# A change to a kernel

A Trainium2 kernel in raw Bass for eight cores. Each change is traced through the code before it is run; then its result is given, and at the end why.

## The reference

~~~python
import jax, jax.numpy as jnp
from jax import lax
import numpy as np
D_MODEL = 2048
BATCH = 4
SEQ = 2048
DEPTH = 1
D_MIX = D_MODEL
D_CONV = D_MIX // 2
D_MLSTM = D_MIX - D_CONV
N_MLSTM_HEADS = 4
DV_HEAD = D_MLSTM // N_MLSTM_HEADS
DQK_HEAD = DV_HEAD // 2
D_QK = N_MLSTM_HEADS * DQK_HEAD
CONV_WIDTH = 3
CHUNK = 64
D_FF = 5632
D_PLE = 256
EPS = 1e-6
D_IN_PROJ = 3 * D_CONV + 2 * D_QK + 2 * D_MLSTM + 2 * N_MLSTM_HEADS
kernel_name = "hymba_style_shortconv_mlstm_convffn_ple"
def rmsnorm(x, g):
    xf = x.astype(jnp.float32)
    y = xf * lax.rsqrt(jnp.mean(xf * xf, axis=-1, keepdims=True) + EPS)
    return (y * g.astype(jnp.float32)).astype(x.dtype)
def causal_dwconv3(u, w):
    S = u.shape[1]
    up = jnp.pad(u, ((0, 0), (CONV_WIDTH - 1, 0), (0, 0)))
    y = up[:, 0:S] * w[0]
    for j in range(1, CONV_WIDTH):
        y = y + up[:, j:j + S] * w[j]
    return y
def mlstm_chunkwise(q, k, v, ig, fg):
    Bn, H, S, dk = q.shape
    dv = v.shape[-1]
    nc = S // CHUNK
    def to_chunks(a):
        a = a.astype(jnp.float32).reshape((Bn, H, nc, CHUNK) + a.shape[3:])
        return jnp.moveaxis(a, 2, 0)
    logf = jax.nn.log_sigmoid(fg.astype(jnp.float32))
    logi = ig.astype(jnp.float32)
    xs = (to_chunks(q), to_chunks(k), to_chunks(v), to_chunks(logf), to_chunks(logi))
    causal = jnp.tril(jnp.ones((CHUNK, CHUNK), dtype=bool))
    def step(carry, xs_c):
        C, n, m = carry
        qb, kb, vb, lf, li = xs_c
        b = jnp.cumsum(lf, axis=-1)
        dlog = b[..., :, None] - b[..., None, :] + li[..., None, :]
        dlog = jnp.where(causal, dlog, -jnp.inf)
        inter = b + m[..., None]
        m_t = jnp.maximum(inter, jnp.max(dlog, axis=-1))
        dw = jnp.exp(dlog - m_t[..., None])
        a_inter = jnp.exp(inter - m_t)
        s = jnp.einsum('bhtd,bhsd->bhts', qb, kb) * dw
        num = (a_inter[..., None] * jnp.einsum('bhvd,bhtd->bhtv', C, qb)
               + jnp.einsum('bhts,bhsv->bhtv', s, vb))
        den = a_inter * jnp.einsum('bhd,bhtd->bht', n, qb) + jnp.sum(s, axis=-1)
        den = jnp.maximum(jnp.abs(den), jnp.exp(-m_t))
        h = num / den[..., None]
        b_tot = b[..., -1]
        wlog = b_tot[..., None] - b + li
        m_new = jnp.maximum(b_tot + m, jnp.max(wlog, axis=-1))
        a_prev = jnp.exp(b_tot + m - m_new)
        w = jnp.exp(wlog - m_new[..., None])
        C_new = a_prev[..., None, None] * C + jnp.einsum('bhs,bhsv,bhsd->bhvd', w, vb, kb)
        n_new = a_prev[..., None] * n + jnp.einsum('bhs,bhsd->bhd', w, kb)
        return (C_new, n_new, m_new), h
    init = (jnp.zeros((Bn, H, dv, dk), jnp.float32),
            jnp.zeros((Bn, H, dk), jnp.float32),
            jnp.zeros((Bn, H), jnp.float32))
    _, hs = lax.scan(step, init, xs)
    return jnp.moveaxis(hs, 0, 2).reshape(Bn, H, S, dv)
def hybrid_mixer(h, w_in, b_igate, b_fgate, short_conv_w, mh_norm_g, w_out):
    Bn, S, _ = h.shape
    proj = h @ w_in
    idx = np.cumsum([D_CONV, D_CONV, D_CONV, D_QK, D_QK, D_MLSTM, D_MLSTM, N_MLSTM_HEADS]).tolist()
    gb, gc, u, q, k, v, o, ig, fg = jnp.split(proj, idx, axis=-1)
    y_conv = gb * causal_dwconv3(gc * u, short_conv_w)
    def heads(a, d):
        return a.reshape(Bn, S, N_MLSTM_HEADS, d).transpose(0, 2, 1, 3)
    qh = heads(q, DQK_HEAD) * (DQK_HEAD ** -0.5)
    kh = heads(k, DQK_HEAD)
    vh = heads(v, DV_HEAD)
    igh = (ig.astype(jnp.float32) + b_igate.astype(jnp.float32)).transpose(0, 2, 1)
    fgh = (fg.astype(jnp.float32) + b_fgate.astype(jnp.float32)).transpose(0, 2, 1)
    hm = mlstm_chunkwise(qh, kh, vh, igh, fgh).transpose(0, 2, 1, 3)
    hm = hm * lax.rsqrt(jnp.mean(hm * hm, axis=-1, keepdims=True) + EPS)
    hm = hm.reshape(Bn, S, D_MLSTM) * mh_norm_g.astype(jnp.float32)
    y_m = (jax.nn.sigmoid(o.astype(jnp.float32)) * hm).astype(h.dtype)
    return jnp.concatenate([y_conv, y_m], axis=-1) @ w_out
def conv_ffn(h, w_up, ffn_conv_w, ffn_conv_b, w_down):
    up = causal_dwconv3(h @ w_up, ffn_conv_w) + ffn_conv_b
    g, u = jnp.split(up, 2, axis=-1)
    return (jax.nn.silu(g) * u) @ w_down
def setup_inputs(seed: int = 0) -> dict:
    key = jax.random.key(seed)
    ks = jax.random.split(key, 20)
    f32 = jnp.float32
    nrm = lambda k, shape, s: jax.random.normal(k, shape, f32) * s
    H = N_MLSTM_HEADS
    return {
        "x": nrm(ks[0], (BATCH, SEQ, D_MODEL), 1.0),
        "p": nrm(ks[1], (DEPTH, BATCH, SEQ, D_PLE), 1.0),
        "norm_mix_g": 1.0 + nrm(ks[2], (DEPTH, D_MODEL), 0.1),
        "w_in": nrm(ks[3], (DEPTH, D_MODEL, D_IN_PROJ), D_MODEL ** -0.5),
        "b_igate": nrm(ks[4], (DEPTH, H), 0.1) - 1.0,
        "b_fgate": nrm(ks[5], (DEPTH, H), 0.5) + 3.0,
        "short_conv_w": nrm(ks[6], (DEPTH, CONV_WIDTH, D_CONV), CONV_WIDTH ** -0.5),
        "mh_norm_g": 1.0 + nrm(ks[7], (DEPTH, D_MLSTM), 0.1),
        "w_out": nrm(ks[8], (DEPTH, D_MIX, D_MODEL), D_MIX ** -0.5),
        "norm_ffn_g": 1.0 + nrm(ks[9], (DEPTH, D_MODEL), 0.1),
        "w_up": nrm(ks[10], (DEPTH, D_MODEL, 2 * D_FF), D_MODEL ** -0.5),
        "ffn_conv_w": nrm(ks[11], (DEPTH, CONV_WIDTH, 2 * D_FF), CONV_WIDTH ** -0.5),
        "ffn_conv_b": nrm(ks[12], (DEPTH, 2 * D_FF), 0.01),
        "w_down": nrm(ks[13], (DEPTH, D_FF, D_MODEL), D_FF ** -0.5),
        "norm_ple_g": 1.0 + nrm(ks[14], (DEPTH, D_MODEL), 0.1),
        "w_ple_gate": nrm(ks[15], (DEPTH, D_MODEL, D_MODEL), D_MODEL ** -0.5),
        "w_ple_proj": nrm(ks[16], (DEPTH, D_PLE, D_MODEL), D_PLE ** -0.5),
        "final_norm_g": 1.0 + nrm(ks[17], (D_MODEL,), 0.1),
    }
def reference(x, p, norm_mix_g, w_in, b_igate, b_fgate, short_conv_w, mh_norm_g, w_out,
              norm_ffn_g, w_up, ffn_conv_w, ffn_conv_b, w_down, norm_ple_g, w_ple_gate,
              w_ple_proj, final_norm_g):
    for i in range(DEPTH):
        h = rmsnorm(x, norm_mix_g[i])
        x = x + hybrid_mixer(h, w_in[i], b_igate[i], b_fgate[i], short_conv_w[i],
                             mh_norm_g[i], w_out[i])
        h = rmsnorm(x, norm_ffn_g[i])
        x = x + conv_ffn(h, w_up[i], ffn_conv_w[i], ffn_conv_b[i], w_down[i])
        h = rmsnorm(x, norm_ple_g[i])
        gate = jax.nn.sigmoid((h @ w_ple_gate[i]).astype(jnp.float32)).astype(x.dtype)
        x = x + gate * (p[i] @ w_ple_proj[i])
    return rmsnorm(x, final_norm_g)
~~~

## The kernel

This version passes the check below. Parts that the changes do not touch are left out, as marked.

~~~python
import contextlib
import numpy as np
import concourse.bass as bass
import concourse.mybir as mybir
from concourse.bass_utils import run_bass_kernel_spmd
F32 = mybir.dt.float32
BF16 = mybir.dt.bfloat16
AF = mybir.ActivationFunctionType
ALU = mybir.AluOpType
EPS = 1e-6
NS = 4
N_DMA_SEMS = 8
C_G1, C_G2, C_G3, C_GF = 0, 16, 32, 48
C_SCW = 64
C_FCW = 88
C_FCB = 352
C_BIF = 440
C_GMH = 448
C_TRI = 1472
C_ONE = 1600
C_IDN = 1728
NCST = 1856
class Res:
    __slots__ = ("name", "writer", "readers", "rdma")
    def __init__(self, name):
        self.name = name
        self.writer = None
        self.readers = {}
        self.rdma = []
class Op:
    __slots__ = ("eng", "fn", "deps", "signal", "sem", "val", "is_dma")
    def __init__(self, eng, fn, is_dma):
        self.eng = eng
        self.fn = fn
        self.deps = []
        self.signal = False
        self.sem = None
        self.val = 0
        self.is_dma = is_dma
ENGS = ("pe", "act", "dve", "pool", "sp")
class Prog:
    def __init__(self, nc):
        self.nc = nc
        self.ops = {e: [] for e in ENGS}
    def op(self, eng, fn, reads=(), writes=(), dma=False):
        o = Op(eng, fn, dma)
        deps = []
        for r in reads:
            if r.writer is not None:
                deps.append(r.writer)
        for w in writes:
            if w.writer is not None:
                deps.append(w.writer)
            deps.extend(w.readers.values())
            deps.extend(w.rdma)
        seen = set()
        for d in deps:
            if id(d) in seen or d is o:
                continue
            seen.add(id(d))
            if d.eng == "pe" and eng == "pe" and not d.is_dma:
                continue
            d.signal = True
            o.deps.append(d)
        for r in reads:
            if dma:
                r.rdma.append(o)
            else:
                r.readers[eng] = o
        for w in writes:
            w.writer = o
            w.readers = {}
            w.rdma = []
        self.ops[eng].append(o)
        return o
    def alias(self, new, olds):
        for r in olds:
            for d in ([r.writer] if r.writer is not None else []) + list(r.readers.values()) + r.rdma:
                new.rdma.append(d)
    def emit(self):
        nc = self.nc
        with contextlib.ExitStack() as st:
            esem = {e: st.enter_context(nc.semaphore("s_" + e)) for e in ENGS}
            dsem = {e: [st.enter_context(nc.semaphore("d_%s%d" % (e, i))) for i in range(N_DMA_SEMS)]
# ... lines 85 to 98 left out
            def run(e, eng):
                seen = {}
                nd = 0
                for o in self.ops[e]:
                    waits = {}
                    for d in o.deps:
                        k = id(d.sem)
                        if k not in waits or waits[k][1] < d.val:
                            waits[k] = (d.sem, d.val)
                    if o.is_dma:
                        if nd >= N_DMA_SEMS:
                            k = id(o.sem)
                            v = o.val - 16
                            if k not in waits or waits[k][1] < v:
                                waits[k] = (o.sem, v)
                        nd += 1
# ... lines 115 to 125 left out
            def _(eng):
                run("pe", eng)
            @block.scalar
            def _(eng):
                run("act", eng)
            @block.vector
            def _(eng):
                run("dve", eng)
            @block.gpsimd
            def _(eng):
                run("pool", eng)
            @block.sync
            def _(eng):
                run("sp", eng)
def build_nc(debug=()):
    nc = bass.Bass("TRN2", target_bir_lowering=False)
    dt_in = lambda n, s: nc.dram_tensor(n, s, F32, kind="ExternalInput").ap()
# ... lines 143 to 153 left out
    outT = nc.dram_tensor("outT", [2048, 1024], F32, kind="ExternalOutput").ap()
    dbg_out = {}
    for name, shape in debug:
        dbg_out[name] = nc.dram_tensor("dbg_" + name, list(shape), F32, kind="ExternalOutput").ap()
    kview = lambda w: w.rearrange("(k p) n -> p k n", p=128)
    w_ppv, pTv, outTv = map(kview, (w_pp, pT, outT))
    blk = lambda wb, cb, kc=16: wb[cb].rearrange("p (k n) -> p k n", k=kc)
    slab_off = {}
    _o = 0
# ... lines 163 to 167 left out
    P = Prog(nc)
    sb = nc.alloc_sbuf_tensor
    cst = sb("cst_sb", [128, NCST], F32)
    cbf = sb("cbf", [128, 256], BF16)
    ones_bf = cbf[:, 0:128]
    ident_bf = cbf[:, 128:256]
    wsl = sb("wsl", [128, NS, 4096], BF16)
    hT = sb("hT", [128, 16, 1152], BF16)
    arena = sb("arena", [128, 16416], F32)
    yTt = sb("yT", [128, 16416], BF16)
    NE = 7296
    regE = sb("regE", [128, NE], F32)
    psA = nc.alloc_psum_tensor("psA", [128, 3, 512], F32)
    psB = nc.alloc_psum_tensor("psB", [128, 3, 512], F32)
    psC = nc.alloc_psum_tensor("psC", [128, 512], F32)
    psD = nc.alloc_psum_tensor("psD", [128, 1024], BF16)
# ... lines 184 to 191 left out
    def set_pools(tm, fm):
        pools["tm"] = tm
        pools["fm"] = fm
    Rcst = Res("cst")
    Rcbf = Res("cbf")
    RhT = [Res("hT%d" % k) for k in range(16)]
    ar_bf = arena[:, :].bitcast(BF16)
    slab = [arena[:, 0:4096].rearrange("p (k n) -> p k n", k=16),
            arena[:, 4096:8192].rearrange("p (k n) -> p k n", k=16)]
    Rslab = [Res("slab0"), Res("slab1")]
    slab_p = [arena[:, 2048 * i:2048 * (i + 1)].rearrange("p (k n) -> p k n", k=16) for i in range(4)]
    Rslab_p = [Res("slabp%d" % i) for i in range(4)]
    k_tm = ar_bf[:, 0:4608].rearrange("p (t n) -> p t n", t=9)
    vw = ar_bf[:, 4608:13824].rearrange("p (t h n) -> p t h n", t=9, h=4)
    kT = ar_bf[:, 13824:18432].rearrange("p (h n) -> p h n", h=4)
    qT = ar_bf[:, 18432:23040].rearrange("p (h n) -> p h n", h=4)
    og = ar_bf[:, 23040:32256].rearrange("p (t n) -> p t n", t=9)
    k_tm_p = ar_bf[:, 18432:22016].rearrange("p (t n) -> p t n", t=7)
    vw_p = ar_bf[:, 22016:29184].rearrange("p (t h n) -> p t h n", t=7, h=4)
    RqT = [Res("qT%d" % h) for h in range(4)]
    RkT = [Res("kT%d" % h) for h in range(4)]
    Rk_tm = [Res("k_tm%d" % t) for t in range(9)]
    Rvw = [Res("vw%d" % t) for t in range(9)]
    Rog = [Res("og%d" % t) for t in range(9)]
    Rk_tm_p = [Res("k_tm_p%d" % t) for t in range(7)]
    Rvw_p = [Res("vw_p%d" % t) for t in range(7)]
    resAB = Rk_tm + Rvw + RkT
    resC = RqT + Rog
    resCp = Rk_tm_p + Rvw_p
    xres = arena[:, 0:16416].rearrange("p (k n) -> p k n", k=16)
    Rxres = [Res("xres%d" % k) for k in range(16)]
    yT = yTt[:, :].rearrange("p (k n) -> p k n", k=16)
    RyT = [Res("yT%d" % k) for k in range(16)]
    hTp = yTt[:, 0:16 * 896].rearrange("p (k n) -> p k n", k=16)
    RhTp = [Res("hTp%d" % k) for k in range(16)]
    aT = yTt[:, 0:16 * 1024].rearrange("p (k n) -> p k n", k=16)
    RaT = [Res("aT%d" % k) for k in range(16)]
    ppw = yTt[:, 0:4096].rearrange("p (k n) -> p k n", k=2)
    Rppw = Res("ppw")
    pTb = yTt[:, 4096:6144].rearrange("p (k n) -> p k n", k=2)
    RpTb = Res("pTb")
    e_bf = regE[:, :].bitcast(BF16)
    E32 = regE[:, 0:1024].rearrange("p (h n) -> p h n", h=4)
    Cbf = e_bf[:, 2048:3072].rearrange("p (h n) -> p h n", h=4)
    Sm = e_bf[:, 3072:3584].rearrange("p (h n) -> p h n", h=4)
    ym = e_bf[:, 3584:4608]
    junk = regE[:, 2304:2560]
    so = [2560]
    def small(n):
        v = regE[:, so[0]:so[0] + n]
        so[0] += n
        return v
    class GateSet:
        def __init__(self, T, tag):
            self.T = T
            r3 = lambda v: v.rearrange("p (t n) -> p t n", t=T)
            self.gates = r3(small(8 * T))
            self.etmp = r3(small(4 * T))
            self.nlf = r3(small(4 * T))
            self.arg = r3(small(4 * T))
            self.wp = r3(small(4 * T))
            self.ebt = r3(small(4 * T))
            self.ebs = r3(small(4 * T))
            o = so[0]
            self.wpb = e_bf[:, 2 * o:2 * o + 4 * T].rearrange("p (t n) -> p t n", t=T)
            so[0] += 2 * T
            mk = lambda n: Res(n + tag)
            self.Rgates, self.Retmp, self.Rnlf, self.Rarg = mk("gates"), mk("etmp"), mk("nlf"), mk("arg")
            self.Rwp, self.Rwpb, self.Rebt, self.Rebs = mk("wp"), mk("wpb"), mk("ebt"), mk("ebs")
        def all_res(self):
            return [self.Rgates, self.Retmp, self.Rnlf, self.Rarg, self.Rwp, self.Rwpb, self.Rebt, self.Rebs]
    Gp = GateSet(7, "_p")
    Gx = GateSet(9, "_x")
# ... lines 265 to 269 left out
    Rrs_col = Res("rs_col")
    rs = small(512)
    assert so[0] <= 4100
    RE32 = [Res("E32_%d" % h) for h in range(4)]
# ... lines 274 to 276 left out
    Rsm = {n: Res(n) for n in "d1 d2 d3 rec cc ss t1 t2 lnr rr rowsc".split()}
    Rrs = Res("rs")
    mlstm_small_res = RE32 + RCbf + [RSm, Rym, Rjunk, REn, Rnbf, Rrs] + list(Rsm.values()) + Gp.all_res() + Gx.all_res()
    gcs = [regE[:, 4100:5129], regE[:, 5129:6158]]
# ... lines 281 to 289 left out
    Rupu = [Res("upu0"), Res("upu1")]
    rs2 = regE[:, 4140:5166]
    acc = regE[:, 5166:6192]
    tmpq = regE[:, 6192:7218]
    unr = [acc, tmpq]
    Rrs2 = Res("rs2"); Racc = Res("acc"); Rtmpq = Res("tmpq")
    Runr = [Res("unr0"), Res("unr1")]
    sgt = [regE[:, 0:512], regE[:, 512:1024]]
    ppt = [regE[:, 1024:1536], regE[:, 1536:2048]]
    Rsgt = [Res("sgt0"), Res("sgt1")]
    Rppt = [Res("ppt0"), Res("ppt1")]
    cs = lambda off, n=1: cst[:, off:off + n]
    triM = cst[:, C_TRI:C_TRI + 128]
    onesF = cst[:, C_ONE:C_ONE + 128]
# ... lines 304 to 306 left out
    def wget(i):
        while wstate["issued"] < min(i + NS, len(wq)):
            j = wstate["issued"]
            src, kc, ncol = wq[j]
            dst = wsl[:, j % NS, 0:kc * ncol].rearrange("p (k n) -> p k n", k=kc)
            o = P.op("pool", lambda e, dst=dst, src=src: e.dma_start(out=dst, in_=src),
                     writes=[Rslot[j % NS]], dma=True)
            if j < NS and wstate.get("gate") is not None:
                g = wstate["gate"]
                g.signal = True
                o.deps.append(g)
            wstate["issued"] += 1
        src, kc, ncol = wq[i]
        return wsl[:, i % NS, 0:kc * ncol].rearrange("p (k n) -> p k n", k=kc), Rslot[i % NS]
    tasks = []
    def task(src, kc, ncol, fn):
        tasks.append(("w", (src, kc, ncol), fn))
    def call(fn):
        tasks.append(("c", None, fn))
    def run_tasks():
        for t in tasks:
            if t[0] == "w":
                wq.append(t[1])
        n = 0
        for t in tasks:
            if t[0] == "w":
                slot, rs_ = wget(n)
                n += 1
                t[2](slot, rs_)
            else:
                t[2]()
    def tap(name, ap, reads):
        if name in dbg_out:
            P.op("pool", lambda e: e.dma_start(out=dbg_out[name], in_=ap), reads=reads, writes=[Res("dbg")], dma=True)
    def rstd_from_psum(ps_ap, out_rs, Rps, Rout, div):
        P.op("act", lambda e: e.activation(out=out_rs, in_=ps_ap, func=AF.Ln, bias=EPS, scale=1.0 / div),
             reads=[Rps], writes=[Rout])
        P.op("act", lambda e: e.activation(out=out_rs, in_=out_rs, func=AF.Exp, scale=-0.5),
             reads=[Rout], writes=[Rout])
    def norm_slab(c0, s, n, goff, dst, Rdst, W=256):
        w = min(W, n - s * W)
        if W == 256:
            sl = slab[s % 2][:, :, 0:w]
            Rs = Rslab[s % 2]
        else:
            sl = slab_p[s % 4][:, :, 0:w]
            Rs = Rslab_p[s % 4]
        so_, _w = slab_off[(c0, s)]
        assert _w == w
        o = P.op("sp", lambda e: e.dma_start(out=sl, in_=xsl[:, so_:so_ + 16 * w].rearrange("p (k n) -> p k n", k=16)),
# ... lines 357 to 378 left out
        Rs = Rslab_p[s % 4]
# ... lines 380 to 391 left out
    def prefix_rs():
        P.op("act", lambda e: e.activation(out=rs_col[:, 0:7], in_=psC[:, 64:71], func=AF.Ln, bias=EPS, scale=1.0 / 2048.0),
             reads=[RpsC], writes=[Rrs_col])
        P.op("act", lambda e: e.activation(out=rs_col[:, 0:7], in_=rs_col[:, 0:7], func=AF.Exp, scale=-0.5),
             reads=[Rrs_col], writes=[Rrs_col])
    def sumsq_hook(f, col0, w, first):
        if first:
            P.op("act", lambda e: e.activation(out=acc[:, 0:w], in_=xres[:, f, col0:col0 + w], func=AF.Square),
                 reads=[Rxres[f]], writes=[Racc])
        else:
            P.op("act", lambda e: e.activation(out=tmpq[:, 0:w], in_=xres[:, f, col0:col0 + w], func=AF.Square),
                 reads=[Rxres[f]], writes=[Rtmpq])
            P.op("dve", lambda e: e.tensor_tensor(out=acc[:, 0:w], in0=acc[:, 0:w], in1=tmpq[:, 0:w], op=ALU.add),
                 reads=[Racc, Rtmpq], writes=[Racc])
    def next_bank():
        tm = pools["tm"]
        b = tm[pools["tmi"] % len(tm)]
        pools["tmi"] += 1
        return b
    def next_group():
        fm = pools["fm"]
        g = fm[pools["fmi"] % len(fm)]
        pools["fmi"] += 1
        return g
    def tok_major_proj(slot, Rs, src, Rsrc, tile_list, ncol, evac):
        for t in tile_list:
            ps, Rp = next_bank()
            for k in range(16):
                P.op("pe", lambda e, k=k, t=t, ps=ps: e.matmul(ps[:, 0:ncol], lhsT=src[:, k, t * 128:(t + 1) * 128],
                                                                rhs=slot[:, k, 0:ncol], start=(k == 0), stop=(k == 15)),
                     reads=[Rsrc[k], Rs], writes=[Rp])
            evac(t, ps[:, 0:ncol], Rp)
    def feat_major_proj(slot, Rs, j, src, Rsrc, kc, col_slices, Rsrc_fn=None, k_outer=False):
        ps, Rb = next_group()
        if k_outer:
            order = [(si, k) for k in range(kc) for si in range(len(col_slices))]
        else:
            order = [(si, k) for si in range(len(col_slices)) for k in range(kc)]
        for si, k in order:
            c0, w = col_slices[si]
            rd = [Rs] + (Rsrc_fn(k, si) if Rsrc_fn is not None else [Rsrc[k]])
            P.op("pe", lambda e, k=k, si=si, c0=c0, w=w: e.matmul(
                ps[:, si, 0:w], lhsT=slot[:, k, j * 128:(j + 1) * 128], rhs=src[:, k, c0:c0 + w],
                start=(k == 0), stop=(k == kc - 1)),
                 reads=rd, writes=[Rb[si]])
        return ps, Rb
    def gate_math(G):
        T = G.T
# ... lines 440 to 458 left out
    def if_task(G, src, Rsrc, rsc=None):
        T = G.T
        def consume(slot, Rs):
            for t in range(T):
                for k in range(16):
                    P.op("pe", lambda e, k=k, t=t: e.matmul(psC[:, t * 8:t * 8 + 8], lhsT=src[:, k, t * 128:(t + 1) * 128],
                                                             rhs=slot[:, k, 0:8], start=(k == 0), stop=(k == 15)),
                         reads=[Rsrc[k], Rs], writes=[RpsC])
            pc = psC[:, 0:8 * T].rearrange("p (t n) -> p t n", t=T)
            bias_b = cst[:, C_BIF:C_BIF + 8].unsqueeze(1).broadcast_to([128, T, 8])
            if rsc is None:
                P.op("dve", lambda e: e.tensor_tensor(out=G.gates, in0=pc, in1=bias_b, op=ALU.add),
                     reads=[RpsC, Rcst], writes=[G.Rgates])
            else:
                P.op("dve", lambda e: e.tensor_tensor(out=G.gates, in0=pc, in1=rsc[:, 0:T].unsqueeze(2).broadcast_to([128, T, 8]), op=ALU.mult),
                     reads=[RpsC, Rrs_col], writes=[G.Rgates])
                P.op("dve", lambda e: e.tensor_tensor(out=G.gates, in0=G.gates, in1=bias_b, op=ALU.add),
                     reads=[G.Rgates, Rcst], writes=[G.Rgates])
            gate_math(G)
        task(w_if[:, :].rearrange("p (k n) -> p k n", k=16), 16, 8, consume)
    def v_task(G, src, Rsrc, vwb, Rvwb, h, rsc=None):
        def consume(slot, Rs):
            def evac(t, ps, Rp):
                if rsc is None:
                    P.op("dve", lambda e: e.tensor_scalar(out=vwb[:, t, h, :], in0=ps, scalar1=G.wp[:, t, h:h + 1], scalar2=None,
                                                          op0=ALU.mult), reads=[Rp, G.Rwp], writes=[Rvwb[t]])
                else:
                    P.op("dve", lambda e: e.tensor_scalar(out=vwb[:, t, h, :], in0=ps, scalar1=rsc[:, t:t + 1], scalar2=G.wp[:, t, h:h + 1],
                                                          op0=ALU.mult, op1=ALU.mult), reads=[Rp, G.Rwp, Rrs_col], writes=[Rvwb[t]])
            tok_major_proj(slot, Rs, src, Rsrc, range(G.T), 256, evac)
        task(blk(w_in_b, 16 + h), 16, 256, consume)
    qk_slices = [(0, 384), (384, 384), (768, 384)]
    def k_task(G, src, Rsrc, kb, Rkb, j, with_kT, rsc=None):
        def consume(slot, Rs):
            def evac(t, ps, Rp):
                if rsc is None:
                    P.op("act", lambda e: e.activation(out=kb[:, t, 256 * j:256 * (j + 1)], in_=ps, func=AF.Copy),
                         reads=[Rp], writes=[Rkb[t]])
                else:
                    P.op("act", lambda e: e.activation(out=kb[:, t, 256 * j:256 * (j + 1)], in_=ps, func=AF.Identity, scale=rsc[:, t:t + 1]),
                         reads=[Rp, Rrs_col], writes=[Rkb[t]])
            tok_major_proj(slot, Rs, src, Rsrc, range(G.T), 256, evac)
            if with_kT and j == 1:
                tb = [(psD[:, 0:512], RpsD), (psC[:, :].bitcast(BF16)[:, 0:512], RpsC)]
                for t in range(G.T):
                    pt, Rpt = tb[t % 2]
                    for h in range(4):
                        P.op("pe", lambda e, t=t, h=h, pt=pt: e.transpose(pt[:, h * 128:(h + 1) * 128], kb[:, t, h * 128:(h + 1) * 128], ident_bf),
                             reads=[Rkb[t], Rcbf], writes=[Rpt])
                    P.op("act", lambda e, t=t, pt=pt: e.activation(out=kT[:, :, t * 128:(t + 1) * 128],
                                                                   in_=pt.rearrange("p (h n) -> p h n", h=4), func=AF.Copy),
                         reads=[Rpt], writes=RkT)
        task(blk(w_in_b, 14 + j), 16, 256, consume)
    def q_task(j):
        def consume(slot, Rs):
            for jj in range(2):
                h = 2 * j + jj
                ps, Rb = feat_major_proj(slot, Rs, jj, hT, RhT, 16, qk_slices)
                P.op("act", lambda e, ps=ps, h=h: e.activation(out=qT[:, h, :].rearrange("p (s n) -> p s n", s=3),
                                                                in_=ps[:, :, 0:384], func=AF.Identity, scale=float(128 ** -0.5)),
                     reads=Rb, writes=[RqT[h]])
        task(blk(w_in_b, 12 + j), 16, 256, consume)
    def o_task(j):
        def consume(slot, Rs):
            def evac(t, ps, Rp):
                P.op("act", lambda e: e.activation(out=junk[:, 0:256], in_=ps, func=AF.Sigmoid), reads=[Rp], writes=[Rjunk])
                P.op("dve", lambda e: e.tensor_tensor(out=og[:, t, 256 * j:256 * (j + 1)], in0=junk[:, 0:256],
                                                      in1=cst[:, C_GMH + 256 * j:C_GMH + 256 * (j + 1)], op=ALU.mult),
                     reads=[Rjunk, Rcst], writes=[Rog[t]])
            tok_major_proj(slot, Rs, hT, RhT, range(9), 256, evac)
        task(blk(w_in_b, 20 + j), 16, 256, consume)
# ... lines 530 to 533 left out
    def prev_ebt(G, T):
        if T > 0:
            return G.ebt[:, T - 1, :], G.Rebt
        return Gp.ebt[:, 6, :], Gp.Rebt
    def mlstm_part1(G, T):
# ... lines 539 to 555 left out
        S = Rsm
# ... lines 557 to 618 left out
        ps, Rb = feat_major_proj(slot, Rs, j, hT, RhT, 16, gb_slices if kind == "gb" else cg_slices)
# ... lines 620 to 641 left out
    def conv_task(kind, b, split):
        st = {}
        col = {"gc": 4, "u": 8, "gb": 0}[kind] + b
        def consume(slot, Rs):
            st["slot"], st["Rs"] = slot, Rs
            conv_chunk(kind, b, 0, slot, Rs)
            if not split:
                conv_chunk(kind, b, 1, slot, Rs)
        task(blk(w_in_b, col), 16, 256, consume)
        if split:
            return lambda: conv_chunk(kind, b, 1, st["slot"], st["Rs"])
        return None
    def setup():
        P.op("sp", lambda e: e.dma_start(out=cst[:, :], in_=cst_d[:, :]), writes=[Rcst], dma=True)
        P.op("dve", lambda e: e.tensor_copy(out=cbf[:, 0:128], in_=cst[:, C_ONE:C_ONE + 128]), reads=[Rcst], writes=[Rcbf])
        P.op("dve", lambda e: e.tensor_copy(out=cbf[:, 128:256], in_=cst[:, C_IDN:C_IDN + 128]), reads=[Rcst], writes=[Rcbf])
    call(setup)
    for s in range(7):
        call(lambda s=s: prefix_slab(s))
    call(prefix_rs)
    def ext_norm_alias():
        for r in Rslab:
            P.alias(r, Rslab_p)
# ... lines 665 to 674 left out
    def phase_c_begin():
        for r in resAB:
            P.alias(r, Rslab)
        set_pools(banksB, [(psB, RpsB)])
# ... lines 679 to 682 left out
    for h in range(4):
        call(sweep[1 + h])
        v_task(Gx, hT, RhT, vw, Rvw, h)
    for j in range(2):
        call(sweep[5 + j])
        k_task(Gx, hT, RhT, k_tm, Rk_tm, j, True)
    def phase_d_begin():
        for r in resC:
            P.alias(r, resCp)
        set_pools(banksA + banksB, [(psA, RpsA), (psB, RpsB)])
    call(phase_d_begin)
    for j in range(2):
        q_task(j)
    for j in range(4):
        o_task(j)
    def phase_e_begin():
        for r in conv_res:
            P.alias(r, [Rsqd])
        for r in RyT:
            P.alias(r, RhTp)
        set_pools(banksB, [(psB, RpsB)])
    call(phase_e_begin)
    conv_list = []
    for b in range(4):
        conv_list += [("gc", b), ("u", b), ("gb", b)]
    ci = 0
    for T in range(9):
        call(lambda T=T: mlstm_part1(Gx, T))
        second = conv_task(conv_list[ci][0], conv_list[ci][1], True); ci += 1
        if T < 8:
            call(lambda T=T: mlstm_update(Gx, T, k_tm, Rk_tm, vw, Rvw, True))
        call(lambda T=T: mlstm_transposes(T))
        call(second)
        if T < 3:
            conv_task(conv_list[ci][0], conv_list[ci][1], False); ci += 1
    assert ci == 12
    call(lambda: tap("yT", yTt[:, 0:16416], RyT))
    def xreload():
        set_pools(banksA + banksB, [(psA, RpsA), (psB, RpsB)])
        for k in range(16):
            P.alias(Rxres[k], resAB + resC + Rslab)
        for k4 in range(4):
            P.op("sp", lambda e, k4=k4: e.dma_start(out=xres[:, 4 * k4:4 * k4 + 4, :],
                                                    in_=xr[:, 4104 * k4:4104 * (k4 + 1)].rearrange("p (k n) -> p k n", k=4)),
                 writes=Rxres[4 * k4:4 * k4 + 4], dma=True)
        for r in (Racc, Rtmpq, Rrs2):
            P.alias(r, conv_res + mlstm_small_res)
    call(xreload)
    x_slices = [(342 * s, 342) for s in range(3)]
    own_slices = [(0, 512), (512, 512)]
    three = lambda v: v.rearrange("p (s n) -> p s n", s=3)
    two = lambda v: v.rearrange("p (s n) -> p s n", s=2)
    Rrs2s = [Res("rs2s%d" % si) for si in range(3)]
    Rtl = Res("tbl")
    def table_preload():
        P.op("act", lambda e: e.activation(out=regE[:, 4110:4111], in_=cst[:, C_ONE:C_ONE + 1], func=AF.Ln), reads=[Rcst], writes=[Rtl])
    def pre_scale(f, col0, w, goff):
        P.op("act", lambda e: e.activation(out=hT[:, f, 0:w], in_=xres[:, f, col0:col0 + w], func=AF.Identity, scale=cs(goff + f)),
             reads=[Rxres[f], Rcst], writes=[RhT[f]])
    def sumsq_finish(slices, Rout):
        for si, (s0, w) in enumerate(slices):
            P.op("pe", lambda e, s0=s0, w=w: e.matmul(psC[:, 0:w], lhsT=onesF, rhs=acc[:, s0:s0 + w], start=True, stop=True),
                 reads=[Racc, Rcst], writes=[RpsC])
            rstd_from_psum(psC[:, 0:w], rs2[:, s0:s0 + w], RpsC, Rout[si], 2048.0)
    def wout_task(b):
        def consume(slot, Rs):
            if b == 0:
                table_preload()
            for j in range(2):
                f = 2 * b + j
                ps, Rb = feat_major_proj(slot, Rs, j, yT, RyT, 16, x_slices)
                P.op("dve", lambda e, ps=ps, f=f: e.tensor_tensor(out=three(xres[:, f, :]), in0=ps[:, :, 0:342],
                                                                  in1=three(xres[:, f, :]), op=ALU.add),
                     reads=Rb + [Rxres[f]], writes=[Rxres[f]])
                pre_scale(f, 0, 1026, C_G2)
                sumsq_hook(f, 0, 1026, f == 0)
        task(blk(w_out_b, b), 16, 256, consume)
    for b in range(8):
        wout_task(b)
    def ffn_begin():
        tap("x1", arena[:, 0:16416], Rxres)
        for si in range(3):
            P.alias(Rrs2s[si], [Rrs2])
        for r in RaT:
            P.alias(r, RyT)
        for r in Rupg + Rupu:
            P.alias(r, conv_res + mlstm_small_res)
    call(ffn_begin)
    groups = [(0, 16), (16, 16), (32, 12)]
    ust = {"n": 0}
    def conv_evac(ps, Rb, dst, Rdst, cidx):
        w0, w1, w2 = (cs(C_FCW + 3 * cidx + i) for i in range(3))
        u = unr[ust["n"] % 2]
        Ru = Runr[ust["n"] % 2]
        if ust["n"] == 0:
            sumsq_finish(x_slices, Rrs2s)
            P.alias(Runr[0], [Racc])
            P.alias(Runr[1], [Rtmpq])
        ust["n"] += 1
        P.op("dve", lambda e: e.tensor_tensor(out=three(u), in0=ps[:, :, 0:342], in1=three(rs2), op=ALU.mult),
             reads=Rb + Rrs2s, writes=[Ru])
        P.op("act", lambda e: e.activation(out=dst, in_=u[:, 2:1026], func=AF.Identity, bias=cs(C_FCB + cidx), scale=w2),
             reads=[Ru, Rcst], writes=[Rdst])
        P.op("dve", lambda e: e.scalar_tensor_tensor(out=dst, in0=u[:, 1:1025], scalar=w1, in1=dst, op0=ALU.mult, op1=ALU.add),
             reads=[Ru, Rdst, Rcst], writes=[Rdst])
        P.op("dve", lambda e: e.scalar_tensor_tensor(out=dst, in0=u[:, 0:1024], scalar=w0, in1=dst, op0=ALU.mult, op1=ALU.add),
             reads=[Ru, Rdst, Rcst], writes=[Rdst])
    def ffg_task(jj):
        def consume(slot, Rs):
            for j in range(2):
                c = 2 * jj + j
                ps, Rb = feat_major_proj(slot, Rs, j, hT, RhT, 16, x_slices)
                conv_evac(ps, Rb, upg[j], Rupg[j], c)
                P.op("act", lambda e, j=j: e.activation(out=upg[j], in_=upg[j], func=AF.Silu),
                     reads=[Rupg[j]], writes=[Rupg[j]])
        task(blk(w_up_b, jj), 16, 256, consume)
    def ffu_task(jj, g0):
        def consume(slot, Rs):
            for j in range(2):
                c = 2 * jj + j
                ps, Rb = feat_major_proj(slot, Rs, j, hT, RhT, 16, x_slices)
                conv_evac(ps, Rb, upu[j], Rupu[j], 44 + c)
                P.op("dve", lambda e, j=j, c=c: e.tensor_tensor(out=aT[:, c - g0, :], in0=upg[j], in1=upu[j], op=ALU.mult),
                     reads=[Rupg[j], Rupu[j]], writes=[RaT[c - g0]])
        task(blk(w_up_b, 22 + jj), 16, 256, consume)
    def wdown_task(g0, gn, cb, last):
        def consume(slot, Rs):
            if last and cb == 0:
                table_preload()
                P.alias(Racc, Runr)
                P.alias(Rtmpq, Runr)
            for j in range(2):
                f = 2 * cb + j
                ps, Rb = feat_major_proj(slot, Rs, j, aT, RaT[0:gn], gn, own_slices, k_outer=(cb == 0 and j == 0))
                P.op("dve", lambda e, ps=ps, f=f: e.tensor_tensor(out=two(xres[:, f, 2:1026]), in0=ps[:, 0:2, 0:512],
                                                                  in1=two(xres[:, f, 2:1026]), op=ALU.add),
                     reads=Rb[0:2] + [Rxres[f]], writes=[Rxres[f]])
                if last:
                    pre_scale(f, 2, 1024, C_G3)
                    sumsq_hook(f, 2, 1024, f == 0)
        task(blk(w_down_b, cb, 44)[:, g0:g0 + gn, :], gn, 256, consume)
    for gi, (g0, gn) in enumerate(groups):
        for jj in range(g0 // 2, (g0 + gn) // 2):
            ffg_task(jj)
            ffu_task(jj, g0)
        for cb in range(8):
            wdown_task(g0, gn, cb, gi == len(groups) - 1)
    Rx2 = [[Res("x2_%d_%d" % (f, sl_)) for sl_ in range(2)] for f in range(16)]
    Racc2 = [Res("acc2_0"), Res("acc2_1")]
    Rrs3 = [Res("rs3_0"), Res("rs3_1")]
    Rrsf = [Res("rsf_0"), Res("rsf_1")]
    def ple_begin():
        tap("x2", arena[:, 0:16416], Rxres)
        P.alias(Rppw, RaT)
        P.alias(RpTb, RaT)
        P.op("pool", lambda e: e.dma_start(out=ppw, in_=w_ppv[:, :, :]), writes=[Rppw], dma=True)
        P.op("pool", lambda e: e.dma_start(out=pTb, in_=pTv[:, :, :]), writes=[RpTb], dma=True)
        for r in Rsgt + Rppt:
            P.alias(r, Rupg + Rupu)
        for f in range(16):
            for sl_ in range(2):
                P.alias(Rx2[f][sl_], [Rxres[f]])
        for sl_ in range(2):
            P.alias(Rrs3[sl_], Rrs2s)
    call(ple_begin)
    pairs = [((psA[:, 0, :], RpsA[0]), (psA[:, 1, :], RpsA[1])),
             ((psA[:, 2, :], RpsA[2]), (psB[:, 0, :], RpsB[0])),
             ((psB[:, 1, :], RpsB[1]), (psB[:, 2, :], RpsB[2]))]
    pr = {"i": 0}
    def pg_task(b, s):
        def consume(slot, Rs):
            for j in range(2):
                f = 2 * b + j
                (pg_, Rg), (pp_, Rp) = pairs[pr["i"] % 3]
                bi = pr["i"] % 2
                pr["i"] += 1
                xs = xres[:, f, 2 + 512 * s:2 + 512 * (s + 1)]
                for k in range(16):
                    P.op("pe", lambda e, k=k, pg_=pg_, j=j: e.matmul(pg_[:, 0:512], lhsT=slot[:, k, j * 128:(j + 1) * 128],
                                                                     rhs=hT[:, k, 512 * s:512 * (s + 1)], start=(k == 0), stop=(k == 15)),
                         reads=[Rs, RhT[k]], writes=[Rg])
                for k in range(2):
                    P.op("pe", lambda e, k=k, pp_=pp_, f=f: e.matmul(pp_[:, 0:512], lhsT=ppw[:, k, f * 128:(f + 1) * 128],
                                                                     rhs=pTb[:, k, 512 * s:512 * (s + 1)], start=(k == 0), stop=(k == 1)),
                         reads=[Rppw, RpTb], writes=[Rp])
                if pr["i"] == 1:
                    sumsq_finish(own_slices, Rrs3)
                    for sl_ in range(2):
                        P.alias(Racc2[sl_], [Racc])
                P.op("dve", lambda e, pg_=pg_, bi=bi: e.tensor_tensor(out=sgt[bi], in0=pg_[:, 0:512], in1=rs2[:, 512 * s:512 * (s + 1)], op=ALU.mult),
                     reads=[Rg, Rrs3[s]], writes=[Rsgt[bi]])
                P.op("act", lambda e, bi=bi: e.activation(out=sgt[bi], in_=sgt[bi], func=AF.Sigmoid), reads=[Rsgt[bi]], writes=[Rsgt[bi]])
                P.op("dve", lambda e, pp_=pp_, bi=bi: e.tensor_tensor(out=ppt[bi], in0=pp_[:, 0:512], in1=sgt[bi], op=ALU.mult),
                     reads=[Rp, Rsgt[bi]], writes=[Rppt[bi]])
                P.op("dve", lambda e, bi=bi, xs=xs: e.tensor_tensor(out=xs, in0=xs, in1=ppt[bi], op=ALU.add),
                     reads=[Rppt[bi], Rx2[f][s]], writes=[Rx2[f][s]])
                a_ = acc[:, 512 * s:512 * (s + 1)]
                if f == 0:
                    P.op("act", lambda e, xs=xs, a_=a_: e.activation(out=a_, in_=xs, func=AF.Square), reads=[Rx2[f][s]], writes=[Racc2[s]])
                else:
                    P.op("act", lambda e, xs=xs: e.activation(out=tmpq[:, 0:512], in_=xs, func=AF.Square), reads=[Rx2[f][s]], writes=[Rtmpq])
                    P.op("dve", lambda e, a_=a_: e.tensor_tensor(out=a_, in0=a_, in1=tmpq[:, 0:512], op=ALU.add),
                         reads=[Racc2[s], Rtmpq], writes=[Racc2[s]])
        task(blk(w_pg_b, b), 16, 256, consume)
    def final_rs(s):
        P.op("pe", lambda e: e.matmul(psC[:, 0:512], lhsT=onesF, rhs=acc[:, 512 * s:512 * (s + 1)], start=True, stop=True),
             reads=[Racc2[s], Rcst], writes=[RpsC])
        P.alias(Rrsf[s], [Rrs3[s]])
        rstd_from_psum(psC[:, 0:512], rs2[:, 512 * s:512 * (s + 1)], RpsC, Rrsf[s], 2048.0)
    def final_ops(s, ks):
        for k in ks:
            xs = xres[:, k, 2 + 512 * s:2 + 512 * (s + 1)]
            P.op("dve", lambda e, k=k, xs=xs: e.scalar_tensor_tensor(out=xs, in0=xs, scalar=cs(C_GF + k), in1=rs2[:, 512 * s:512 * (s + 1)],
                                                                      op0=ALU.mult, op1=ALU.mult),
                 reads=[Rx2[k][s], Rrsf[s], Rcst], writes=[Rx2[k][s]])
            P.op("sp", lambda e, k=k, xs=xs: e.dma_start(out=outTv[:, k, 512 * s:512 * (s + 1)], in_=xs),
                 reads=[Rx2[k][s]], writes=[Res("o")], dma=True)
    for b in range(8):
        pg_task(b, 0)
    early = [[], [0, 1], [2, 3], [4, 5], [6, 7], [8, 9], [10, 11, 12], [13, 14, 15]]
    for b in range(8):
        pg_task(b, 1)
        if b == 0:
            call(lambda: final_rs(0))
        call(lambda b=b: final_ops(0, early[b]))
    call(table_preload)
    call(lambda: final_rs(1))
    call(lambda: final_ops(1, range(16)))
    def finish():
        Rfin = Res("fin")
        for o in P.ops["sp"]:
            if o.is_dma:
                Rfin.rdma.append(o)
        P.op("sp", lambda e: e.nop(), writes=[Rfin])
    call(finish)
    run_tasks()
    P.emit()
    return nc
def _consts(norm_mix_g, norm_ffn_g, norm_ple_g, final_norm_g, short_conv_w, ffn_conv_w, ffn_conv_b,
            b_igate, b_fgate, mh_norm_g):
    c = np.zeros((128, NCST), np.float32)
    pc = lambda v: np.ascontiguousarray(np.asarray(v, np.float32).reshape(-1, 128).T)
    c[:, C_G1:C_G1 + 16] = pc(norm_mix_g)
    c[:, C_G2:C_G2 + 16] = pc(norm_ffn_g)
    c[:, C_G3:C_G3 + 16] = pc(norm_ple_g)
    c[:, C_GF:C_GF + 16] = pc(final_norm_g)
    scw = np.asarray(short_conv_w, np.float32).reshape(3, 8, 128)
    c[:, C_SCW:C_SCW + 24] = scw.transpose(2, 1, 0).reshape(128, 24)
    fcw = np.asarray(ffn_conv_w, np.float32).reshape(3, 88, 128)
    c[:, C_FCW:C_FCW + 264] = fcw.transpose(2, 1, 0).reshape(128, 264)
    c[:, C_FCB:C_FCB + 88] = pc(ffn_conv_b)
    c[:, C_BIF:C_BIF + 4] = np.asarray(b_igate, np.float32).reshape(1, 4)
    c[:, C_BIF + 4:C_BIF + 8] = np.asarray(b_fgate, np.float32).reshape(1, 4)
    c[:, C_GMH:C_GMH + 1024] = np.asarray(mh_norm_g, np.float32).reshape(1, 1024)
    c[:, C_TRI:C_TRI + 128] = np.triu(np.ones((128, 128), np.float32))
    c[:, C_ONE:C_ONE + 128] = 1.0
    c[:, C_IDN:C_IDN + 128] = np.eye(128, dtype=np.float32)
    return c
def make_in_maps(x, p, norm_mix_g, w_in, b_igate, b_fgate, short_conv_w, mh_norm_g, w_out,
                 norm_ffn_g, w_up, ffn_conv_w, ffn_conv_b, w_down, norm_ple_g, w_pg, w_pp, final_norm_g):
    x = np.asarray(x, np.float32)
# ... lines 944 to 946 left out
    def blocked(w, nb):
        w = np.asarray(w, np.float32)
        kc = w.shape[0] // 128
        return np.ascontiguousarray(w.reshape(kc, 128, nb, 256).transpose(2, 1, 0, 3)).reshape(nb, 128, kc * 256)
    w_in0 = np.asarray(w_in[0], np.float32)
    shared = {
# ... lines 953 to 962 left out
    for c in range(8):
# ... lines 964 to 972 left out
        for (c0_, n_, W_) in ((0, 896, 128), (896, 1152, 256)):
            for s_ in range((n_ + W_ - 1) // W_):
                w_ = min(W_, n_ - W_ * s_)
                a0 = c0_ + W_ * s_
                parts.append(x4[:, :, a0:a0 + w_].transpose(1, 0, 2).reshape(128, 16 * w_))
        m["xsl"] = np.ascontiguousarray(np.concatenate(parts, axis=1))
        m["xr"] = np.ascontiguousarray(x4[:, :, 1022:2048].transpose(1, 0, 2)).reshape(128, 16 * 1026)
        m["pT"] = pT
        maps.append(m)
    return maps
def kernel(x, p, norm_mix_g, w_in, b_igate, b_fgate, short_conv_w, mh_norm_g, w_out,
           norm_ffn_g, w_up, ffn_conv_w, ffn_conv_b, w_down, norm_ple_g, w_ple_gate,
# ... lines 985 to 991 left out
    for c in range(8):
        b, half = c // 2, c % 2
        out[b, half * 1024:(half + 1) * 1024, :] = res.results[c]["outT"].T
    return out
~~~

## The check

Each version is built for the chip and then run in the instruction-level simulator with its race detector on. The run must end, and the outputs must be finite and agree with the reference within bounds. A version can fail by a data race, a semaphore race, a deadlock, NaN or inf, wrong values, a read of memory that it has not written, or a refusal by the build. The simulator fills memory that was never written with NaN and refuses most reads of bytes that still belong to an earlier tile.

## Change 1, to the kernel above

~~~diff
--- before.py
+++ after.py
@@ -226,9 +226,9 @@
     RhTp = [Res("hTp%d" % k) for k in range(16)]
     aT = yTt[:, 0:16 * 1024].rearrange("p (k n) -> p k n", k=16)
     RaT = [Res("aT%d" % k) for k in range(16)]
-    ppw = yTt[:, 0:4096].rearrange("p (k n) -> p k n", k=2)
+    ppw = yTt[:, 12288:16384].rearrange("p (k n) -> p k n", k=2)
     Rppw = Res("ppw")
-    pTb = yTt[:, 4096:6144].rearrange("p (k n) -> p k n", k=2)
+    pTb = sb("pTb", [128, 2048], BF16)[:, :].rearrange("p (k n) -> p k n", k=2)
     RpTb = Res("pTb")
     e_bf = regE[:, :].bitcast(BF16)
     E32 = regE[:, 0:1024].rearrange("p (h n) -> p h n", h=4)
@@ -805,26 +805,46 @@
                 P.op("dve", lambda e, j=j, c=c: e.tensor_tensor(out=aT[:, c - g0, :], in0=upg[j], in1=upu[j], op=ALU.mult),
                      reads=[Rupg[j], Rupu[j]], writes=[RaT[c - g0]])
         task(blk(w_up_b, 22 + jj), 16, 256, consume)
+    def wdown_evac(f, ps, Rb, last):
+        P.op("dve", lambda e: e.tensor_tensor(out=two(xres[:, f, 2:1026]), in0=ps[:, 0:2, 0:512],
+                                              in1=two(xres[:, f, 2:1026]), op=ALU.add),
+             reads=Rb[0:2] + [Rxres[f]], writes=[Rxres[f]])
+        if last:
+            pre_scale(f, 2, 1024, C_G3)
+            sumsq_hook(f, 2, 1024, f == 0)
     def wdown_task(g0, gn, cb, last):
         def consume(slot, Rs):
             if last and cb == 0:
                 table_preload()
                 P.alias(Racc, Runr)
                 P.alias(Rtmpq, Runr)
-            for j in range(2):
-                f = 2 * cb + j
-                ps, Rb = feat_major_proj(slot, Rs, j, aT, RaT[0:gn], gn, own_slices, k_outer=(cb == 0 and j == 0))
-                P.op("dve", lambda e, ps=ps, f=f: e.tensor_tensor(out=two(xres[:, f, 2:1026]), in0=ps[:, 0:2, 0:512],
-                                                                  in1=two(xres[:, f, 2:1026]), op=ALU.add),
-                     reads=Rb[0:2] + [Rxres[f]], writes=[Rxres[f]])
-                if last:
-                    pre_scale(f, 2, 1024, C_G3)
-                    sumsq_hook(f, 2, 1024, f == 0)
+            if cb == 0:
+                grp = [next_group(), next_group()]
+                for k in range(gn):
+                    for j in range(2):
+                        for si, (c0, w) in enumerate(own_slices):
+                            P.op("pe", lambda e, k=k, j=j, si=si, c0=c0, w=w: e.matmul(
+                                grp[j][0][:, si, 0:w], lhsT=slot[:, k, j * 128:(j + 1) * 128], rhs=aT[:, k, c0:c0 + w],
+                                start=(k == 0), stop=(k == gn - 1)),
+                                 reads=[Rs, RaT[k]], writes=[grp[j][1][si]])
+                for j in range(2):
+                    wdown_evac(j, grp[j][0], grp[j][1], last)
+            else:
+                for j in range(2):
+                    f = 2 * cb + j
+                    ps, Rb = feat_major_proj(slot, Rs, j, aT, RaT[0:gn], gn, own_slices)
+                    wdown_evac(f, ps, Rb, last)
         task(blk(w_down_b, cb, 44)[:, g0:g0 + gn, :], gn, 256, consume)
+    def ple_loads():
+        P.alias(Rppw, RaT[12:16])
+        P.op("pool", lambda e: e.dma_start(out=ppw, in_=w_ppv[:, :, :]), writes=[Rppw], dma=True)
+        P.op("pool", lambda e: e.dma_start(out=pTb, in_=pTv[:, :, :]), writes=[RpTb], dma=True)
     for gi, (g0, gn) in enumerate(groups):
         for jj in range(g0 // 2, (g0 + gn) // 2):
             ffg_task(jj)
             ffu_task(jj, g0)
+        if gi == len(groups) - 1:
+            call(ple_loads)
         for cb in range(8):
             wdown_task(g0, gn, cb, gi == len(groups) - 1)
     Rx2 = [[Res("x2_%d_%d" % (f, sl_)) for sl_ in range(2)] for f in range(16)]
@@ -833,10 +853,6 @@
     Rrsf = [Res("rsf_0"), Res("rsf_1")]
     def ple_begin():
         tap("x2", arena[:, 0:16416], Rxres)
-        P.alias(Rppw, RaT)
-        P.alias(RpTb, RaT)
-        P.op("pool", lambda e: e.dma_start(out=ppw, in_=w_ppv[:, :, :]), writes=[Rppw], dma=True)
-        P.op("pool", lambda e: e.dma_start(out=pTb, in_=pTv[:, :, :]), writes=[RpTb], dma=True)
         for r in Rsgt + Rppt:
             P.alias(r, Rupg + Rupu)
         for f in range(16):
@@ -849,6 +865,25 @@
              ((psA[:, 2, :], RpsA[2]), (psB[:, 0, :], RpsB[0])),
              ((psB[:, 1, :], RpsB[1]), (psB[:, 2, :], RpsB[2]))]
     pr = {"i": 0}
+    tq = [tmpq[:, 0:512], tmpq[:, 512:1024]]
+    Rtq = [Res("tq0"), Res("tq1")]
+    late = []
+    def ple_rest():
+        if not late:
+            return
+        f, s, bi, pp_, Rp = late.pop()
+        xs = xres[:, f, 2 + 512 * s:2 + 512 * (s + 1)]
+        P.op("dve", lambda e: e.tensor_tensor(out=ppt[bi], in0=pp_[:, 0:512], in1=sgt[bi], op=ALU.mult),
+             reads=[Rp, Rsgt[bi]], writes=[Rppt[bi]])
+        P.op("dve", lambda e: e.tensor_tensor(out=xs, in0=xs, in1=ppt[bi], op=ALU.add),
+             reads=[Rppt[bi], Rx2[f][s]], writes=[Rx2[f][s]])
+        a_ = acc[:, 512 * s:512 * (s + 1)]
+        if f == 0:
+            P.op("act", lambda e: e.activation(out=a_, in_=xs, func=AF.Square), reads=[Rx2[f][s]], writes=[Racc2[s]])
+        else:
+            P.op("act", lambda e: e.activation(out=tq[bi], in_=xs, func=AF.Square), reads=[Rx2[f][s]], writes=[Rtq[bi]])
+            P.op("pool", lambda e: e.tensor_tensor(out=a_, in0=a_, in1=tq[bi], op=ALU.add),
+                 reads=[Racc2[s], Rtq[bi]], writes=[Racc2[s]])
     def pg_task(b, s):
         def consume(slot, Rs):
             for j in range(2):
@@ -856,7 +891,6 @@
                 (pg_, Rg), (pp_, Rp) = pairs[pr["i"] % 3]
                 bi = pr["i"] % 2
                 pr["i"] += 1
-                xs = xres[:, f, 2 + 512 * s:2 + 512 * (s + 1)]
                 for k in range(16):
                     P.op("pe", lambda e, k=k, pg_=pg_, j=j: e.matmul(pg_[:, 0:512], lhsT=slot[:, k, j * 128:(j + 1) * 128],
                                                                      rhs=hT[:, k, 512 * s:512 * (s + 1)], start=(k == 0), stop=(k == 15)),
@@ -869,45 +903,49 @@
                     sumsq_finish(own_slices, Rrs3)
                     for sl_ in range(2):
                         P.alias(Racc2[sl_], [Racc])
+                        P.alias(Rtq[sl_], [Rtmpq])
                 P.op("dve", lambda e, pg_=pg_, bi=bi: e.tensor_tensor(out=sgt[bi], in0=pg_[:, 0:512], in1=rs2[:, 512 * s:512 * (s + 1)], op=ALU.mult),
                      reads=[Rg, Rrs3[s]], writes=[Rsgt[bi]])
                 P.op("act", lambda e, bi=bi: e.activation(out=sgt[bi], in_=sgt[bi], func=AF.Sigmoid), reads=[Rsgt[bi]], writes=[Rsgt[bi]])
-                P.op("dve", lambda e, pp_=pp_, bi=bi: e.tensor_tensor(out=ppt[bi], in0=pp_[:, 0:512], in1=sgt[bi], op=ALU.mult),
-                     reads=[Rp, Rsgt[bi]], writes=[Rppt[bi]])
-                P.op("dve", lambda e, bi=bi, xs=xs: e.tensor_tensor(out=xs, in0=xs, in1=ppt[bi], op=ALU.add),
-                     reads=[Rppt[bi], Rx2[f][s]], writes=[Rx2[f][s]])
-                a_ = acc[:, 512 * s:512 * (s + 1)]
-                if f == 0:
-                    P.op("act", lambda e, xs=xs, a_=a_: e.activation(out=a_, in_=xs, func=AF.Square), reads=[Rx2[f][s]], writes=[Racc2[s]])
-                else:
-                    P.op("act", lambda e, xs=xs: e.activation(out=tmpq[:, 0:512], in_=xs, func=AF.Square), reads=[Rx2[f][s]], writes=[Rtmpq])
-                    P.op("dve", lambda e, a_=a_: e.tensor_tensor(out=a_, in0=a_, in1=tmpq[:, 0:512], op=ALU.add),
-                         reads=[Racc2[s], Rtmpq], writes=[Racc2[s]])
+                if pr['i'] == 1:
+                    tap('sg', sgt[0], [Rsgt[0]])
+                    tap('rs', rs2[:, 0:1024], Rrs3)
+                    tap('x2q', xres[:, 0, 2:1026], [Rxres[0]])
+                ple_rest()
+                if pr['i']==2:
+                    tap('pp', ppt[0], [Rppt[0]])
+                    tap('x3', xres[:, 0, 2:1026], [Rx2[0][0]])
+                late.append((f, s, bi, pp_, Rp))
         task(blk(w_pg_b, b), 16, 256, consume)
     def final_rs(s):
         P.op("pe", lambda e: e.matmul(psC[:, 0:512], lhsT=onesF, rhs=acc[:, 512 * s:512 * (s + 1)], start=True, stop=True),
              reads=[Racc2[s], Rcst], writes=[RpsC])
         P.alias(Rrsf[s], [Rrs3[s]])
         rstd_from_psum(psC[:, 0:512], rs2[:, 512 * s:512 * (s + 1)], RpsC, Rrsf[s], 2048.0)
-    def final_ops(s, ks):
+    def final_ops(s, ks, pool_ks=()):
         for k in ks:
             xs = xres[:, k, 2 + 512 * s:2 + 512 * (s + 1)]
-            P.op("dve", lambda e, k=k, xs=xs: e.scalar_tensor_tensor(out=xs, in0=xs, scalar=cs(C_GF + k), in1=rs2[:, 512 * s:512 * (s + 1)],
-                                                                      op0=ALU.mult, op1=ALU.mult),
-                 reads=[Rx2[k][s], Rrsf[s], Rcst], writes=[Rx2[k][s]])
+            if k in pool_ks:
+                P.op("pool", lambda e, xs=xs: e.tensor_tensor(out=xs, in0=xs, in1=rs2[:, 512 * s:512 * (s + 1)], op=ALU.mult),
+                     reads=[Rx2[k][s], Rrsf[s]], writes=[Rx2[k][s]])
+                P.op("act", lambda e, k=k, xs=xs: e.activation(out=xs, in_=xs, func=AF.Identity, scale=cs(C_GF + k)),
+                     reads=[Rx2[k][s], Rcst], writes=[Rx2[k][s]])
+            else:
+                P.op("dve", lambda e, k=k, xs=xs: e.scalar_tensor_tensor(out=xs, in0=xs, scalar=cs(C_GF + k), in1=rs2[:, 512 * s:512 * (s + 1)],
+                                                                         op0=ALU.mult, op1=ALU.mult),
+                     reads=[Rx2[k][s], Rrsf[s], Rcst], writes=[Rx2[k][s]])
             P.op("sp", lambda e, k=k, xs=xs: e.dma_start(out=outTv[:, k, 512 * s:512 * (s + 1)], in_=xs),
                  reads=[Rx2[k][s]], writes=[Res("o")], dma=True)
-    for b in range(8):
-        pg_task(b, 0)
     early = [[], [0, 1], [2, 3], [4, 5], [6, 7], [8, 9], [10, 11, 12], [13, 14, 15]]
     for b in range(8):
         pg_task(b, 1)
         if b == 0:
             call(lambda: final_rs(0))
         call(lambda b=b: final_ops(0, early[b]))
+    call(ple_rest)
     call(table_preload)
     call(lambda: final_rs(1))
-    call(lambda: final_ops(1, range(16)))
+    call(lambda: final_ops(1, range(16), (2, 5, 8, 11, 14)))
     def finish():
         Rfin = Res("fin")
         for o in P.ops["sp"]:
~~~

### Trace

1. Hunks in order.
 - `ppw` moves from `yTt` columns 0:4096 to 12288:16384. `pTb` leaves `yTt` for its own tensor, [128, 2048] BF16.
 - `wdown_evac` is factored out. In `wdown_task`, `cb == 0` takes two PSUM groups and runs k outermost over both j. `ple_loads` is called after the last group's up tasks.
 - `ple_begin` loses its two loads.
 - `tq`, `Rtq`, `late` and `ple_rest` are added. The second half of each `pg_task` step is deferred by one step, and the accumulation moves to Pool.
 - `pg_task` gains `P.alias(Rtq[sl_], [Rtmpq])` and some taps.
 - `final_ops` gains `pool_ks`. The loop `for b in range(8): pg_task(b, 0)` is removed. `call(ple_rest)` is added before the last `table_preload`.

2. Space for `pTb`. Bytes per partition in the printed allocations: cst 7424, cbf 512, wsl 32768, hT 36864, arena 65664, yT 32832, regE 29184, together 205248. Adding 4096 gives 209344. The Trainium skill puts usable SBUF at about 208 KiB, which leaves about 3,500. Lines 163 to 167 and 184 to 191 are left out, so an allocation there cannot be excluded, but no printed line overflows.

3. Does the early `ppw` load overwrite live activations? `aT` rows 12 to 15 cover 12*1024 = 12288 up to 16384, exactly the new `ppw`. The last group is `(32, 12)`, so `ffu_task` writes `aT[:, c - 32]` for rows 0 to 11 and `wdown_task` reads `RaT[0:12]`. Rows 12 to 15 were last read by PE in group `(16, 16)`. `P.alias(Rppw, RaT[12:16])` puts those writers and readers in `Rppw.rdma`, and the DMA names `writes=[Rppw]`, so it waits for them. `pTb` has fresh bytes with one writer, and the projection matmul names `RpTb` as a read, so it waits for the load.

4. The `cb == 0` matmuls. `xreload` leaves `fm` as psA and psB, so two calls of `next_group` give two different three-bank tensors. Trip k=0 starts banks 0 and 1 of each: four groups in four different banks, so no `start` clears another group's bits. Middle trip k=6 accumulates; last trip k=11 (or 15) stops. Writes name `grp[j][1][si]`, and the evacuation reads `Rb[0:2]`, matching. The lambdas bind k, j, si, c0 and w as defaults; `grp` and `slot` belong to one call of `consume`. In `wdown_evac`, f and ps are parameters, so binding is safe.

5. The deferral through `late`. Step 1 (f=0) pushes its tuple with bi=0; `ple_rest` before it finds nothing. Step 2 (f=1, pair 1, bi=1) runs its own matmuls and sigmoid, then `ple_rest` finishes f=0 from pair 0 and sgt[0]. Step 3 takes pair 2 and sgt[0] again; its write of sgt[0] follows the recorded DVE read of sgt[0]. Pair 0 returns at step 4, after its reader is recorded. A middle step, 9 (f=8, pair 2, bi=0), finishes f=7 from pair 1. The final f=15 is flushed by `call(ple_rest)` before `final_rs(1)`. Nothing is lost in the queue.

6. `tq` and the Pool add. The halves 0:512 and 512:1024 fit in the 1026 columns of `tmpq`. The alias is placed at step 1, before the first ACT write of `Rtq`, so that write carries the old users of `tmpq`. The Pool add reads `Racc2[s]` and `Rtq[bi]`, all SBUF, which Pool may access. A same-engine dependency is dropped only for `pe`, so successive Pool adds get waits.
 Can Pool block behind weight DMAs? `wget` issues ahead into the slot of task i-1 and waits for its PE reads. Every dependency points to an operation traced earlier, and the queues keep trace order, so no cycle forms. The unseen part of `run` is not relied on for more.

7. Final scaling on Pool. For k in 2, 5, 8, 11, 14, Pool multiplies by rs2, ACT then scales by `cs(C_GF + k)`, and the SP DMA follows. Each names `Rx2[k][1]` as read and write where it modifies it, so the chain is ordered. The product equals the former fused one.

8. The removed loop. After the change, which calls of `pg_task` remain? Only `pg_task(b, 1)`, for b = 0 to 7. Inside, the column slices of the gate and projection work depend on s: the matmul uses `hT[:, k, 512:1024]`, and `ple_rest` takes `f, s` from the tuple, so `xs` is `xres[:, f, 514:1026]`. The new code has no second append to `late` with s=0 and no loop over s. So columns 2:514 of `xres` never receive `gate * (p @ w_ple_proj)`.

9. What then reaches the output for s=0? `final_rs(0)` still runs after `pg_task(0, 1)`. It reads `acc[:, 0:512]` under `Racc2[0]`, which no one has written, and `alias` fills only `rdma`, which reads ignore. Is that an unordered read? The last writer of `acc` there is the DVE add in `sumsq_hook`; `sumsq_finish` at step 1 made PE wait for it through `Racc`. The Trainium skill says matmuls start and complete in program order, so the later matmul on PE comes after that wait. The bytes are defined: the squared sum of x2. `f == 0` at s=1 writes only columns 512:1024, so it leaves them alone.

10. `final_ops(0, ...)` then multiplies `xres[:, k, 2:514]` by that rstd and the final gain. Its `writes=[Rx2[k][0]]` carries the aliased users of `Rxres[k]`, so it is ordered after the last down projection. It stores to `outTv[:, k, 0:512]`. All values are finite and written.

11. Size of the error. `w_ple_proj` is scaled by D_PLE ** -0.5 and p has unit variance, so p @ w_ple_proj has standard deviation about 1; the sigmoid gate is about 0.5. The missing term is near 0.5 per element against an x of order 1 to 2, in the first 512 of every core's 1024 tokens. Rounding cannot account for that, and the final norm does not restore it.

12. Remaining places. Weights are queued from `tasks`, so dropping eight tasks shortens `wq` consistently. The `pr["i"] == 1` block now runs at f=0, s=1 and still finishes both halves of rs2 through `own_slices`. Its extra taps emit nothing unless the name is in `dbg_out`. No wait went away that another access needed.

13. Weighing. The space margin in step 2 is the only other exposure, and it is not shown to overflow. No race, hang or unwritten read follows from the printed lines. The omission of the s=0 gate pass is certain on every schedule, so the forecast is a run that ends with finite outputs that miss the reference in half of the tokens.

Verdict before the run: it gives wrong values (chance of passing: 3 in 100).

### Result

The version gave wrong values.

~~~text
output 0 (4, 2048, 2048): relative error 2.544e-01 (under 2e-2 is asked for); farthest at (0, 1522, 18): 0.6176538467407227 for -2.544576406478882
~~~

## Trying a fix

Step 8 found this fault. Row 1522 of batch 0 is column 498 of core 1's half, inside the s=0 slice, where 0.6177 stands for -2.5446 and feature 18 is k=0. The repair must append the eight `pg_task(b, 0)` tasks before the s=1 loop.

~~~diff
--- before.py
+++ after.py
@@ -937,4 +937,6 @@
             P.op("sp", lambda e, k=k, xs=xs: e.dma_start(out=outTv[:, k, 512 * s:512 * (s + 1)], in_=xs),
                  reads=[Rx2[k][s]], writes=[Res("o")], dma=True)
+    for b in range(8):
+        pg_task(b, 0)
     early = [[], [0, 1], [2, 3], [4, 5], [6, 7], [8, 9], [10, 11, 12], [13, 14, 15]]
     for b in range(8):
~~~

All 32 pairs of f and s enter `late`. The tuple of f=15, s=0 is finished in the first step of `pg_task(0, 1)`, before `final_rs(0)`; the last one is finished by `call(ple_rest)`. The Pool adds then write `Racc2[0]` too, and PE waits for them. No space is added. The two halves of `acc` and `tmpq` carry aliases made at step 1. The remaining risk lies in left-out lines. Chance of passing: 95 in 100.

The patched version passed the check.

The pass confirms that the missing s=0 tasks were the whole failure, and that the left-out lines hold no second fault that the check sees; the patched version was not run on a chip. The patch cures the fault by restoring the computation, adds no wait of its own and takes back nothing of the change but the removal of the loop: the early `ppw` load, the deferral and the Pool work all stay. No single hunk of the change was tested alone.

## Why change 1 failed

The rule comes from the reference and the code: every token needs `gate * (p @ w_ple_proj)`, and a call of `pg_task` covers only the slice that its `s` names. Before the change the loop over `pg_task(b, 0)` updated `xres` and `acc` for the first slice ahead of `final_rs(0)` and `final_ops(0, early[b])`. A chip would be harmed too, since the instructions are simply missing from the program (not run).

The trace in hindsight. The forecast was right. Step 8 decided it by listing the calls of `pg_task` that remain; step 9 followed what `final_rs(0)` then reads, and step 11 placed the damage in the first 512 of each core's 1024 tokens. The doubt in step 2 about left-out allocations is settled, since the version was built and ran to a compared output. The patched version keeps the early `ppw` load, the Pool adds and the `late` queue of steps 3, 5 and 6, and it passed the same check.

To carry over. When a change defers or rewrites the body of a task, list the calls that still issue it, one per slice, and check that each slice which is later normalised and stored still has its producing pass.
